# A change to a kernel

A Trainium2 kernel in raw Bass. Each change is traced through the code before it is run; then its result is given, and at the end why.

## The inputs

From the reference program:

~~~python
D_MODEL = 2048
BATCH = 1
SEQ = 256
DEPTH = 2
A_WIDTH = D_MODEL // 2
B_WIDTH = D_MODEL - A_WIDTH
A_GROUPS = 8
A_GROUP_DIM = A_WIDTH // A_GROUPS
CHUNK = 128
CONV_WIDTH = 3
ATTN_HEAD_DIM = 128
ATTN_HEADS = D_MODEL // ATTN_HEAD_DIM
DILATED_BRANCHES = ((128, 1), (512, 4), (2048, 16))
ATTN_BLOCK = 128
ROPE_THETA = 10000.0
FFN_DIM = 4 * D_MODEL
N_EVEN = (DEPTH + 1) // 2
N_ODD = DEPTH // 2
RMS_EPS = 1e-6
LN_EPS = 1e-5
ROPE_DIM = 64
Q_BLOCK = 128
NORM_EPS = 1e-6
NEG_INF = -1e30
DA_HEADS = 4
DA_QK_DIM = 64
DA_V_DIM = 128
DA_WIDTH = DA_HEADS * DA_V_DIM
DA_SUBLN_EPS = 1e-5
SW_HEADS = 16
SW_KV_HEADS = 2
SW_HEAD_DIM = 64
SW_WINDOW = 128
SW_WIDTH = SW_HEADS * SW_HEAD_DIM
SW_KV_WIDTH = SW_KV_HEADS * SW_HEAD_DIM
MLA_HEADS = 4
MLA_NOPE_DIM = 128
MLA_ROPE_DIM = 64
MLA_V_DIM = 128
MLA_Q_RANK = 512
MLA_KV_RANK = 512
MLA_WIDTH = MLA_HEADS * MLA_V_DIM
D_MIX = DA_WIDTH + SW_WIDTH + MLA_WIDTH
D_IN = 5952
_drawn_inputs = setup_inputs
def setup_inputs(seed=0):
    out = dict(first_inputs(seed))
    for name, value in second_inputs(seed + 1).items():
        if name != "x":
            out[name + "_2"] = value
    return out
def setup_inputs(seed=0):
    import zlib
    import numpy as np
    out = dict(_drawn_inputs(seed))
    spreads = {}
    factors = {'pre_norm_w_2': 3.189,
     'post_norm_w_2': 4.845,
     'diff_lambda_q1_2': 3.382,
     'diff_lambda_k1_2': 3.653,
     'diff_lambda_q2_2': 8.0,
     'diff_lambda_k2_2': 4.761,
     'diff_subln_w_2': 8.0,
     'sink_logits_2': 7.836,
     'mla_q_norm_w_2': 8.0,
     'mla_kv_norm_w_2': 8.0}
    for name, (base, spread) in spreads.items():
        noise = np.random.default_rng([zlib.crc32(name.encode()), seed]).standard_normal(out[name].shape)
        drawn = base * np.exp(spread * noise) if base else spread * noise
        out[name] = jnp.asarray(drawn.astype(out[name].dtype))
    for name, factor in factors.items():
        out[name] = (out[name] * factor).astype(out[name].dtype)
    return out
~~~

## The kernel

This version passes the check below. Parts that the changes do not touch are left out, as marked.

~~~python
import math
import numpy as np
import concourse.bass as bass
from concourse import mybir
from contextlib import ExitStack
F32 = mybir.dt.float32
F32R = mybir.dt.float32r
I32 = mybir.dt.int32
ACT = mybir.ActivationFunctionType
ALU = mybir.AluOpType
AXIS_X = mybir.AxisListType.X
P = 128
# ... lines 13 to 15 left out
KB = D // P
UNITS = 16
# ... lines 18 to 21 left out
DA_HEADS, SW_BLOCKS, MLA_HEADS = 4, 8, 4
N_MIX0 = 5 * A_BLOCKS
N_OUT = KB
N_MLP = FFN_QUARTERS * 2 * KB
N_QKV = 3 * HEADS
N_DA = 4 * DA_HEADS
N_KV = 4
N_SW = 2 * SW_BLOCKS
N_LATENT = 8
N_MLA = 2 * MLA_HEADS
N_LAYER2 = N_DA + N_KV + N_SW + N_LATENT + N_MLA + N_OUT
C_MIX0 = 0
C_OUT0 = C_MIX0 + N_MIX0
C_MLP0 = C_OUT0 + N_OUT
C_QKV = C_MLP0 + N_MLP
C_OUT1 = C_QKV + N_QKV
# ... lines 38 to 43 stand in the diff
LN_EPS = 1e-5
SUBLN_EPS = 1e-5
MASKED = -1e30
NORM_GROUPS = [(0, 1), (1, 1)] + [(b, 2) for b in range(2, KB, 2)]
STAT_AT, SPREAD_AT = 0, 6
LATE = 4
LATENT = 4
COLS = 3 * P
NORMS = 6
G_PRE = 0
G_POST = G_PRE + NORMS * KB
CONV = G_POST + NORMS * KB
Q_NORM = CONV + 3 * A_BLOCKS
KV_NORM = Q_NORM + LAYERS * LATENT
SUBLN = KV_NORM + LAYERS * LATENT
SINK = SUBLN + LAYERS
# ... lines 60 to 67 left out
def build(nc, stream, x_t, columns, lambdas, w_spatial, b_spatial, positions, tables, out):
    ctx = ExitStack()
    with ctx:
# ... lines 71 to 73 left out
        def sem(name):
            if name not in sems:
                sems[name] = ctx.enter_context(nc.semaphore(name))
            return sems[name]
        with nc.sbuf_tensor("raw", [P, 4, UNITS * P], F32) as raw:
            pass
        w_low = sb("w_low", [P, 4, UNITS * P], F32R)
        w_high = sb("w_high", [P, 4, UNITS * P], F32R)
        xs = sb("xs", [P, KB, 2, TOKENS], F32R)
        with nc.sbuf_tensor("x_squares", [P, KB, TOKENS], F32) as x_squares:
            pass
        inner = sb("inner", [P, KB, 2, TOKENS], F32R)
        h = sb("h", [P, KB, TOKENS])
        with nc.sbuf_tensor("branch", [P, KB, TOKENS], F32) as branch:
            pass
        with nc.sbuf_tensor("latent", [P, 2 * LATENT, 2, TOKENS], F32R) as latent:
# ... lines 90 to 135 left out
        def neg_max(bank, t=None):
            return small[:, 2 * bank:2 * bank + 2] if t is None else small[:, 2 * bank + t:2 * bank + t + 1]
        def denom(bank, t=None):
            return small[:, 4 + 2 * bank:6 + 2 * bank] if t is None else small[:, 4 + 2 * bank + t:5 + 2 * bank + t]
        def inverse(bank, t=None):
            return small[:, 8 + 2 * bank:10 + 2 * bank] if t is None else small[:, 8 + 2 * bank + t:9 + 2 * bank + t]
# ... lines 142 to 149 left out
        acc = [psum_bank(f"acc{i}") for i in range(4)]
# ... lines 151 to 153 left out
        landed = [sem(f"landed_{s}") for s in range(4)]
        high_ready, low_ready = sem("high_ready"), sem("low_ready")
        product_done, summed = sem("product_done"), sem("summed")
        def dyn(t, i):
            return t[:, i] if isinstance(i, int) else t[:, bass.ds(i, 1)].rearrange("p a b -> p (a b)")
        def dyn2(t, i, part):
            if isinstance(i, int):
                return t[:, i, part]
            return t[:, bass.ds(i, 1), part].rearrange("p a b -> p (a b)")
        def dyn_col(t, i):
            return t[:, i:i + 1] if isinstance(i, int) else t[:, bass.ds(i, 1)]
# ... lines 165 to 168 left out
        def at(value):
            return max(value, 0) if isinstance(value, int) else value
        block = ctx.enter_context(nc.Block())
        @block.sync
        def _(sp):
            def load(c, s):
                sp.dma_start(raw[:, s, :], stream[c] if isinstance(c, int)
                             else stream[bass.ds(c, 1)].rearrange("a p n -> (a p) n")).then_inc(landed[s], 16)
            sp.dma_start(col[:, :], columns).then_inc(sem("columns_landed"), 16)
            half = UNITS * P // 2
            for part in range(4):
                b = part * KB // 4
                sp.dma_start(h[:, b:b + KB // 4, :], x_t[:, b:b + KB // 4, :]).then_inc(sem(f"x_landed_{part}"), 16)
                if part == 0:
                    sp.dma_start(raw[:, 0, 0:half], stream[0, :, 0:half]).then_inc(sem("first_landed"), 16)
                if part == 1:
                    sp.dma_start(raw[:, 0, half:], stream[0, :, half:]).then_inc(landed[0], 16)
            for s in range(1, 4):
                load(s, s)
            sp.dma_start(consts[:, :], tables).then_inc(sem("tables_landed"), 16)
            sp.dma_start(spatial, w_spatial).then_inc(sem("spatial_landed"), 16)
# ... lines 190 to 196 stand in the diff
            for c in range(LOADED - LOADED % 4, LOADED):
                sp.wait_ge(product_done, c - 3)
                load(c, c % 4)
            for part in range(4):
                b = part * KB // 4
                sp.wait_ge(sem("h_ready"), KB * (NORMS - 1) + b + KB // 4)
                sp.dma_start(out[:, b:b + KB // 4, :], h[:, b:b + KB // 4, :]).then_inc(sem("out_written"), 16)
            sp.wait_ge(sem("out_written"), 4 * 16)
        @block.tensor
        def _(pe):
            def high_unit(s, kt, x):
# ... lines 208 to 216 stand in the diff
                first_of[0] = 0
                for kt in range(units):
                    if hooks and kt in hooks:
                        hooks[kt]()
                    if ready:
                        ready(kt)
                    high_unit(s, kt, x)
# ... lines 224 to 229 stand in the diff
                pe.wait_ge(high_ready, c + 1)
                pe.wait_ge(summed, c - 3)
                for kt in range(KB):
                    for part in range(2):
                        nc.tensor.matmul(whole, w_high[:, s, kt * P:(kt + 1) * P], x[:, kt, part, :],
                                         start=(kt == 0 and part == 0), stop=False)
                pe.wait_ge(low_ready, c + 1)
                for kt in range(KB):
                    mm = nc.tensor.matmul(whole, w_low[:, s, kt * P:(kt + 1) * P], x[:, kt, 0, :],
                                          start=False, stop=(kt == KB - 1))
                mm.then_inc(product_done, 1)
                pe.wait_ge(sem("square_added"), squares_post(m) + KB - 1)
                column_sums(sum_sq[:, :], True, False)
            def product_first(c, n):
                pe.wait_ge(high_ready, c + 3)
                pe.wait_ge(low_ready, c + 3)
                pe.wait_ge(summed, c - 1)
                pe.wait_ge(sem("xs_high"), KB * n + 1)
                for s in range(3):
                    nc.tensor.matmul(acc[s][:, 0:TOKENS], w_high[:, s, 0:P], xs[:, 0, 0, :], start=True, stop=False,
                                     skip_group_check=True)
                    low_unit(s, 0, xs, False)
                pe.wait_ge(sem("xs_ready"), KB * n + 1)
                for s in range(3):
                    nc.tensor.matmul(acc[s][:, TOKENS:], w_high[:, s, 0:P], xs[:, 0, 1, :], start=False, stop=False,
                                     skip_group_check=True)
                first_of[0] = None
                for kt in range(1, KB):
                    pe.wait_ge(sem("xs_ready"), KB * n + kt + 1)
                    for s in range(3):
                        high_unit(s, kt, xs)
                        mm = low_unit(s, kt, xs, kt == KB - 1)
                        if kt == KB - 1:
                            mm.then_inc(product_done, 1)
            def product_early(c, split0, late, order=None, hooks=None):
# ... lines 265 to 267 left out
                for s in range(3):
                    pe.wait_ge(high_ready, c + s + 1)
                    pe.wait_ge(summed, c + s - 3)
                    for i, kt in enumerate(order[:early]):
# ... lines 272 to 275 left out
                        high_unit(s, kt, inner)
                for s in range(3):
                    for i, kt in enumerate(order[early:]):
                        if s == 0:
                            pe.wait_ge(sem("inner_ready"), split0 + early + i + 1)
                        high_unit(s, kt, inner)
                    pe.wait_ge(low_ready, c + s + 1)
                    for kt in range(KB):
                        mm = low_unit(s, kt, inner, kt == KB - 1)
                    mm.then_inc(product_done, 1)
            def column_sums(part, first, last):
                for n in range(TB):
                    mm = nc.tensor.matmul(extra[:, TOKENS + n:TOKENS + n + 1], part[:, n * P:(n + 1) * P],
                                          ones[:, 0:1], start=(first and n == 0), stop=last, skip_group_check=True)
                return mm
            def sum_over_features(part, done):
                column_sums(part, True, True).then_inc(sem(done), 1)
            def spread(r):
                pe.wait_ge(sem("root_ready"), r + 1)
                for n in range(TB):
                    mm = nc.tensor.matmul(extra[:, n * P:(n + 1) * P], root_of[:, n:n + 1].to_broadcast([P, P]), ident,
                                          start=True, stop=True, skip_group_check=True)
                mm.then_inc(sem("spread_done"), 1)
# ... lines 299 to 306 left out
            def scores(u, bank, pairs, q_ready):
                q_ready()
                pe.wait_ge(sem("prob_t_ready"), at(u - 1))
                for (lo, hi, t0) in ((0, P, 0), (P, COLS, P)):
                    for i, (q, k) in enumerate(pairs):
                        mm = nc.tensor.matmul(score[bank][:, lo:hi], q[:, t0:t0 + P], k[:, 0:hi - lo],
                                              start=(i == 0), stop=(i == len(pairs) - 1))
                mm.then_inc(sem("scores_done"), 1)
            def turn_prob(u, bank, count=1):
                pe.wait_ge(sem("prob_ready"), u + count)
                for lo, to in ((0, 0), (P, P), (2 * P, 2 * P)):
                    mm = nc.tensor.transpose(score[bank][:, to:to + P], prob[:, bank, lo:lo + P], ident)
                mm.then_inc(sem("prob_turned"), count)
            def turn_value(v, o):
                pe.wait_ge(sem("v_scaled"), v + 1)
                pe.wait_ge(sem("out_read"), at(o))
                for n in range(TB):
                    mm = nc.tensor.transpose(head_out[:, TOKENS + n * P:TOKENS + (n + 1) * P],
                                             v_t[:, n * P:(n + 1) * P], ident)
                mm.then_inc(sem("v_turned"), 1)
            def weigh(u, bank, values, o, v=None, part=(0, P), count=1, last=True):
                pe.wait_ge(sem("prob_t_ready"), u + count)
                if v is not None:
                    pe.wait_ge(sem("v_ready"), v + 1)
                pe.wait_ge(sem("out_read"), at(o))
                a, b = part
                nc.tensor.matmul(head_out[a:b, 0:TOKENS], values[:, 0, a:b], prob_t[:, bank, 0:TOKENS],
                                 start=True, stop=False, skip_group_check=True)
                mm = nc.tensor.matmul(head_out[a:b, P:TOKENS], values[:, 1, a:b], prob_t[:, bank, TOKENS:COLS],
# ... lines 336 to 343 stand in the diff
                product(c0 + 3, 3, inner)
                with pe.Fori(1, KB // 4 - 1) as i:
                    for s in range(4):
                        product(c0 + 4 * i + s, s, inner)
                last_products(c0 + KB - 4, m)
            def mlp_section(c0, split0, n, r, m):
                def quarter(q, first, last):
                    c = c0 + 2 * KB * q
                    if first:
                        product_first(c, n)
                        product(c + 3, 3, xs, hooks={STAT_AT: lambda: stat_pre(n, n), SPREAD_AT: lambda: spread(r)})
                    with pe.Fori(int(first), KB // 4) as i:
                        for s in range(4):
                            product(c + 4 * i + s, s, xs)
                    c = c + KB
                    product_early(c, split0 + KB * q, LATE)
                    product(c + 3, 3, inner)
                    with pe.Fori(1, KB // 4 - int(last)) as i:
                        for s in range(4):
                            product(c + 4 * i + s, s, inner)
# ... lines 364 to 366 left out
                with pe.Fori(1, FFN_QUARTERS - 1) as q:
# ... lines 368 to 370 left out
            for part in range(2):
                if part:
                    pe.wait_ge(high_ready, 1)
# ... lines 374 to 376 left out
                pe.wait_ge(low_ready if part else sem("first_low"), 1)
                for kt in range(part * KB // 2, (part + 1) * KB // 2):
                    mm = low_unit(0, kt, xs, kt == KB - 1)
            mm.then_inc(product_done, 1)
# ... lines 381 to 387 left out
            def turn_av(j):
                pe.wait_ge(sem("av_gelu"), j + 1)
                pe.wait_ge(sem("av_copied"), at(j))
                for n in range(TB):
                    mm = nc.tensor.transpose(head_out[:, n * P:(n + 1) * P], (q_t, k_t)[j % 2][:, n * P:(n + 1) * P],
                                             ident)
                mm.then_inc(sem("av_turned"), 1)
# ... lines 395 to 398 left out
            def mix(j):
                pe.wait_ge(sem("av_staged"), j + 1)
                pe.wait_ge(sem("mix_read"), at(j))
                for n in range(TB):
                    mm = nc.tensor.matmul(head_out[:, n * P:(n + 1) * P], v_nat[:, n, :], dyn(spatial, j),
                                          start=True, stop=True, skip_group_check=True)
                mm.then_inc(sem("mix_done"), 1)
# ... lines 406 to 415 left out
            with pe.Fori(1, A_BLOCKS) as j:
# ... lines 417 to 419 left out
            mlp_section(C_MLP0, 16, 1, 2, 1)
# ... lines 421 to 425 left out
            def dilated(i, first):
                for g in range(4):
                    hd, c = 4 * i + g, C_QKV + 12 * i + 3 * g
# ... lines 429 to 450 left out
            with pe.Fori(1, HEADS // 4) as i:
# ... lines 452 to 458 left out
            mlp_section(C_MLP1, 96, 3, 6, 3)
            for l in range(LAYERS):
                c0, u0, o0, v0, r0 = C_LAYER2 + N_LAYER2 * l, 16 + 28 * l, 16 + 16 * l, 16 + 9 * l, 8 + 8 * l
# ... lines 462 to 499 left out
                with pe.Fori(2, DA_HEADS) as hd:
# ... lines 501 to 532 left out
                with pe.Fori(1, SW_BLOCKS // 2) as i:
                    window(i, False)
                def latent_stat(i):
                    pe.wait_ge(sem("latent_squared"), 2 * LATENT * l + i + 1)
                    pe.wait_ge(sem("scale_ready"), 9 + 7 * l + i // LATENT)
                    for n in range(TB):
                        mm = nc.tensor.matmul(extra[:, TOKENS + n:TOKENS + n + 1], latent_sq[:, i % 2, n * P:(n + 1) * P],
                                              ones[:, 0:1], start=(i % LATENT == 0 and n == 0),
                                              stop=(i % LATENT == LATENT - 1), skip_group_check=True)
                    mm.then_inc(sem("latent_counted"), 1)
# ... lines 543 to 552 left out
                def latent_products(c, s, hd):
                    s2 = (s + 2) % 4
                    where = [acc[s][:, 0:TOKENS], acc[s][:, TOKENS:], acc[s2][:, 0:TOKENS], acc[s2][:, TOKENS:]]
                    base = [0, LATENT, LATENT, 0]
                    pe.wait_ge(high_ready, c + 1)
                    pe.wait_ge(summed, c - 1 + int(hd == 0))
                    pe.wait_ge(sem("latent_ready"), 2 * LATENT * (l + 1))
                    for m in range(4):
                        for kt in range(LATENT):
                            w = w_high[:, s, (LATENT * m + kt) * P:(LATENT * m + kt + 1) * P]
                            for part in range(2):
                                nc.tensor.matmul(where[m], w, latent[:, base[m] + kt, part, :],
                                                 start=(m % 2 == 0 and kt == 0 and part == 0), stop=False,
                                                 skip_group_check=True)
                    pe.wait_ge(low_ready, c + 1)
                    for m in range(4):
                        for kt in range(LATENT):
                            w = w_low[:, s, (LATENT * m + kt) * P:(LATENT * m + kt + 1) * P]
                            mm = nc.tensor.matmul(where[m], w, latent[:, base[m] + kt, 0, :], start=False,
                                                  stop=(kt == LATENT - 1), skip_group_check=True)
                    mm.then_inc(product_done, 1)
# ... lines 574 to 586 left out
                    hooks = {6: lambda: mla_scores(hd - 1)} if hd else {
                        4: lambda: latent_stat(N_LATENT - 2), 12: lambda: latent_stat(N_LATENT - 1)}
                    if hd > 1:
                        hooks[2] = lambda: mla_weigh(hd - 2)
                    product(c + 2 * hd, (2 * hd) % 4, xs, hooks=hooks)
                    if hd == 0:
                        spread(r0 + 6)
                    latent_products(c + 2 * hd + 1, (2 * hd + 1) % 4, hd)
                    if hd:
                        mla_turns(hd - 1)
                hd = MLA_HEADS - 1
                out_section(c + N_MLA, 160 + KB * l, 2, 4 + l, hooks={
                    2: lambda: mla_weigh(hd - 1), 6: lambda: mla_scores(hd), 34: lambda: mla_turns(hd),
                    41: lambda: mla_weigh(hd)})
            stat_post(NORMS - 1, 23)
        @block.scalar
        def _(act):
            def high(c, s, units=UNITS):
                act.wait_ge(landed[s], (c - s) * 4 + 16)
                nc.scalar.activation(w_high[:, s, 0:units * P], raw[:, s, 0:units * P], ACT.Copy)\
# ... lines 607 to 617 stand in the diff
                nc.scalar.activation(sq[:, s % 2, :], src, ACT.Square).then_inc(sem("squared"), 1)
            def input_high(n, b):
                nc.scalar.activation(xs[:, b, 0, :], h[:, b, :], ACT.Copy,
                                     scale=column(G_PRE + KB * n + b)).then_inc(sem("xs_high"), 1)
            def norm_input(n, c):
                for b in range(KB):
# ... lines 624 to 631 stand in the diff
                    .then_inc(sem("gained"), 1)
            def out_section(c0, m, more=True):
                def one(i, s):
                    c = c0 + 4 * i + s
                    if more or not isinstance(i, int) or not s:
                        ahead(c, s)
                    square(dyn(branch, 4 * i + s), squares_post(m) + 4 * i + s, s,
                           lambda: act.wait_ge(summed, c + 1))
# ... lines 640 to 650 stand in the diff
                    for s in range(4):
                        one(i, s)
                for s in range(3):
                    one(KB // 4 - 1, s)
                last(KB - 1, 3)
            def split_high(src, b, s):
                act.wait_ge(sem("source_ready"), src + 1)
                nc.scalar.activation(dyn2(inner, b, 0), source[:, s, :], ACT.Copy).then_inc(sem("inner_high"), 1)
            def mlp_section(c0, src0, m, after_first=None):
                def quarter(q, first, last):
                    def up_four(i, first_four):
                        for s in range(4):
                            j = 4 * i + s
                            c = c0 + 2 * KB * q + j
                            if not (first_four and s == 0):
                                ahead(c, s)
                            split_high(src0 + KB * q + j, j, s % 2)
                    if first:
                        up_four(0, True)
                    with act.Fori(int(first), KB // 4) as i:
                        up_four(i, False)
                    def one(i, s):
                        b = 4 * i + s
                        c = c0 + 2 * KB * q + KB + b
                        ahead(c, s)
                        if last:
                            square(dyn(branch, b), squares_post(m) + b, s,
                                   lambda: act.wait_ge(sem("down_added"), 3 * KB * (m // 2) + 2 * KB + b + 1))
                            gain(m, b)
                    with act.Fori(0, KB // 4 - int(last)) as i:
                        for s in range(4):
                            one(i, s)
# ... lines 683 to 693 stand in the diff
                    after_first()
                with act.Fori(1, FFN_QUARTERS - 1) as q:
                    quarter(q, False, False)
                quarter(FFN_QUARTERS - 1, False, True)
            def swap(rot, c, s, half):
                act.wait_ge(summed, c + 1)
                act.wait_ge(sem("rot_sin"), at(rot))
                exchange(y[:, s % 2, :], half)
            def exchange(src, half):
                for a in range(0, P, half):
                    b = a + half if (a // half) % 2 == 0 else a - half
                    cp = nc.scalar.activation(swapped[a:a + half, :], src[b:b + half, :], ACT.Copy)
                cp.then_inc(sem("swapped_ready"), 1)
            def exp_scores(u, bank, sink=None):
                act.wait_ge(sem("negmax_ready"), u + 1)
                for t, (lo, hi) in enumerate(((0, P), (P, COLS))):
                    nc.scalar.activation(prob[:, bank, lo:hi], prob[:, bank, lo:hi], ACT.Exp,
                                         bias=neg_max(bank, t), accum_out=denom(bank, t)).then_inc(sem("exp_ready"), 1)
                if sink is not None:
                    nc.scalar.activation(exp_sink(bank), neg_max(bank), ACT.Exp, bias=sink)\
                        .then_inc(sem("sink_ready"), 1)
            def copy_prob(u, bank, count=1):
                act.wait_ge(sem("prob_turned"), u + count)
                nc.scalar.activation(prob_t[:, bank, :], score[bank][:, 0:COLS], ACT.Copy)\
                    .then_inc(sem("prob_t_ready"), count)
            def copy_value(v, to):
                act.wait_ge(sem("v_turned"), v + 1)
                nc.scalar.activation(to[:, :, :], head_out[:, TOKENS:].rearrange("p (n f) -> p n f", n=TB), ACT.Copy)\
                    .then_inc(sem("v_ready"), 1)
            act.wait_ge(sem("half_set"), 1)
            nc.scalar.activation(sq[:, 0, 0:TB], minus_half[:, :], ACT.Copy)
            act.wait_ge(sem("columns_landed"), 16)
            half = UNITS * P // 2
            for b in range(KB):
# ... lines 728 to 730 left out
                if b == 3:
                    act.wait_ge(sem("first_landed"), 16)
                    nc.scalar.activation(w_high[:, 0, 0:half], raw[:, 0, 0:half], ACT.Copy).then_inc(sem("first_high"), 1)
                if b == 7:
                    act.wait_ge(landed[0], 16)
                    nc.scalar.activation(w_high[:, 0, half:], raw[:, 0, half:], ACT.Copy).then_inc(high_ready, 1)
            high(1, 1)
            high(2, 2)
# ... lines 739 to 742 left out
            def copy_av(j):
                act.wait_ge(sem("av_turned"), j + 1)
                nc.scalar.activation(a_v[:, :, j * P:(j + 1) * P],
                                     head_out[:, 0:TOKENS].rearrange("p (n f) -> p n f", n=TB), ACT.Copy)\
# ... lines 747 to 776 left out
            with act.Fori(1, A_BLOCKS) as j:
                gating(j, False)
            out_section(C_OUT0, 0)
            norm_input(1, C_MLP0)
# ... lines 781 to 786 left out
            mlp_section(C_MLP0, 16, 1, tables_and_lambdas)
            norm_input(2, C_QKV)
            def head_high(hd):
                act.wait_ge(sem("head_done"), hd + 1)
                nc.scalar.activation(dyn2(inner, hd, 0), head_out[:, 0:TOKENS], ACT.Copy)\
                    .then_inc(sem("inner_high"), 1)
            def dilated(i, first):
                for g in range(4):
                    hd, c = 4 * i + g, C_QKV + 12 * i + 3 * g
# ... lines 796 to 810 left out
            with act.Fori(1, HEADS // 4) as i:
# ... lines 812 to 816 left out
            norm_input(3, C_MLP1)
            mlp_section(C_MLP1, 80, 3)
            for l in range(LAYERS):
                c0, u0, o0, v0 = C_LAYER2 + N_LAYER2 * l, 16 + 28 * l, 16 + 16 * l, 16 + 9 * l
# ... lines 821 to 850 left out
                with act.Fori(1, DA_HEADS) as hd:
# ... lines 852 to 882 left out
                with act.Fori(1, SW_BLOCKS // 2) as i:
                    window(i, False)
                c = c0 + N_DA + N_KV + N_SW
                for i in range(N_LATENT):
# ... lines 887 to 890 left out
                    nc.scalar.activation(latent[:, i, 0, :], scaled[:, i % 2, :], ACT.Copy,
# ... lines 892 to 899 left out
                for hd in range(MLA_HEADS):
# ... lines 901 to 907 left out
                    act.wait_ge(product_done, c + 2 * hd + 2)
                    act.wait_ge(sem("rot_sin"), rot0 + 18 + hd)
                    exchange(acc[(s + 3) % 4][:, TOKENS:], 32)
# ... lines 911 to 921 left out
        def _(pool):
            def add_squares(k0, stats=None, count=KB):
                pool.wait_ge(sem("squared"), k0 + 2)
                pool.wait_ge(sem("square_added"), k0)
                if stats is not None:
# ... lines 927 to 952 left out
                root(2 * m + 2)
            for l in range(LAYERS):
                add_squares(squares_post(3 + l), 4 + 5 * l, KB - 1)
                root(7 + 8 * l)
                add_squares(squares_pre(4 + l))
                for i in range(7):
                    root(8 + 8 * l + i)
            add_squares(squares_post(NORMS - 1), 14, KB - 1)
            root(23)
        @block.vector
        def _(dve):
            V = nc.vector
            def low(c, s, units=UNITS):
                dve.wait_ge(high_ready, c + 1)
                V.tensor_tensor(w_low[:, s, 0:units * P], raw[:, s, 0:units * P], w_high[:, s, 0:units * P],
# ... lines 968 to 982 stand in the diff
                                AXIS_X, ALU.add)\
                    .then_inc(summed, 1)
            def scale_by(to, c, s, scale, done):
                dve.wait_ge(summed, c + 1)
                V.tensor_tensor(to, y[:, s % 2, :], scale, ALU.mult).then_inc(sem(done), 1)
            def mean(r, count, eps, stat_sem, value):
                dve.wait_ge(sem(stat_sem), value)
                dve.wait_ge(sem("root_ready"), at(r))
                V.tensor_scalar(mean_of, extra[:, TOKENS:TOKENS + TB], 1.0 / count, eps, ALU.mult, ALU.add)\
                    .then_inc(sem("mean_ready"), 1)
            def scale_out(r, copied, to):
                dve.wait_ge(sem("spread_done"), r + 1)
                V.tensor_copy(to, extra[:, 0:TOKENS]).then_inc(sem("scale_ready"), 1)
                dve.wait_ge(sem("scale_ready"), copied + 1)
            def xs_low(n, b):
                dve.wait_ge(sem("xs_high"), KB * n + b + 1)
                V.scalar_tensor_tensor(out=xs[:, b, 1, :], in0=h[:, b, :], scalar=column(G_PRE + KB * n + b),
# ... lines 1000 to 1010 stand in the diff
                    scale = extra[:, 0:TOKENS].unsqueeze(1).to_broadcast([P, width, TOKENS])
                    stepped = score[i % 2][:, 0:width * TOKENS].rearrange("p (a t) -> p a t", a=width)
                    dve.wait_ge(sem("gained"), KB * m + b + width)
                    V.tensor_tensor(stepped, branch[:, b:b + width, :], scale, ALU.mult)\
                        .then_inc(sem("step_ready"), width)
                    if late:
                        xs_low(n, late.pop(0))
                    dve.wait_ge(sem("step_ready"), KB * m + b + width)
                    V.tensor_tensor(h[:, b:b + width, :], h[:, b:b + width, :], stepped, ALU.add)\
                        .then_inc(sem("h_ready"), width)
                    for i in late:
                        xs_low(n, i)
                    late = list(range(b, b + width)) if c is not None else []
                if c is not None:
                    dve.wait_ge(summed, c - 1)
                    V.tensor_copy(unused, acc[3][:, 0:TB]).then_inc(summed, 1)
                for i in late:
                    xs_low(n, i)
                if c is not None:
                    low(c + 3, 3)
            def norm_scale(r, sd, copied):
                mean(r, D, NORM_EPS, "stat_done", sd + 1)
                scale_out(r, copied, scale_pre[:, :])
            def split_low(split, b, s):
                dve.wait_ge(sem("inner_high"), split + 1)
                V.tensor_tensor(dyn2(inner, b, 1), source[:, s, :], dyn2(inner, b, 0), ALU.subtract)\
                    .then_inc(sem("inner_ready"), 1)
            def out_section(c0, more=True):
                def one(i, s):
                    c = c0 + 4 * i + s
                    sum_halves(c, s, dyn(branch, 4 * i + s))
                    if more or not isinstance(i, int) or not s:
                        ahead(c, s)
                with dve.Fori(0, KB // 4 - 1) as i:
                    for s in range(4):
# ... lines 1046 to 1051 stand in the diff
                        for s in range(4):
                            j = 4 * i + s
                            c = c0 + 2 * KB * q + j
                            up = up0 + KB * q + j
                            sum_halves(c, s)
                            scale_by(scaled[:, s % 2, :], c, s, scale_pre[:, :], "up_scaled")
                            dve.wait_ge(sem("up_scaled"), up + 1)
                            V.scalar_tensor_tensor(out=source[:, s % 2, :], in0=scaled[:, s % 2, :], scalar=0.0,
                                                   in1=scaled[:, s % 2, :], op0=ALU.max, op1=ALU.mult)\
                                .then_inc(sem("source_ready"), 1)
                            if not (first_four and s == 0):
                                ahead(c, s)
                            split_low(split0 + KB * q + j, j, s % 2)
                    if first:
                        up_four(0, True)
                    with dve.Fori(int(first), KB // 4) as i:
                        up_four(i, False)
                    def one(i, s):
                        b = 4 * i + s
                        c = c0 + 2 * KB * q + KB + b
                        if first:
                            sum_halves(c, s, dyn(branch, b))
                        else:
                            sum_halves(c, s)
                            dve.wait_ge(summed, c + 1)
                            V.tensor_tensor(dyn(branch, b), dyn(branch, b), y[:, s % 2, :], ALU.add)\
                                .then_inc(sem("down_added"), 1)
                        ahead(c, s)
                    with dve.Fori(0, KB // 4 - int(last)) as i:
                        for s in range(4):
                            one(i, s)
                    if last:
# ... lines 1084 to 1089 stand in the diff
                quarter(0, True, False)
                with dve.Fori(1, FFN_QUARTERS - 1) as q:
                    quarter(q, False, False)
                quarter(FFN_QUARTERS - 1, False, True)
            def rotate_cos(c, s, table):
                dve.wait_ge(summed, c + 1)
                V.tensor_tensor(scaled[:, 0, :], y[:, s % 2, :], table[:, 0, :], ALU.mult).then_inc(sem("rot_cos"), 1)
            def rotate(rot, cos, table, to, free):
                dve.wait_ge(sem("swapped_ready"), rot + 1)
                V.tensor_tensor(turned[:, :], swapped[:, :], table[:, 1, :], ALU.mult).then_inc(sem("rot_sin"), 1)
                dve.wait_ge(sem("rot_sin"), rot + 1)
                dve.wait_ge(sem("rot_cos"), cos + 1)
                free()
                V.tensor_tensor(to[:, :], scaled[:, 0, :], turned[:, :], ALU.add).then_inc(sem("rotated"), 1)
            def mask_max(u, bank, mask, scale, neg_sink=None):
                dve.wait_ge(sem("scores_done"), u + 1)
# ... lines 1106 to 1109 left out
                for t, (lo, hi) in enumerate(((0, P), (P, COLS))):
                    op = V.tensor_reduce(neg_max(bank, t), prob[:, bank, lo:hi], AXIS_X, ALU.max, negate=True)
                if neg_sink is not None:
# ... lines 1113 to 1116 left out
            def normalise(u, bank, sink=None):
                dve.wait_ge(sem("exp_ready"), 2 * u + 2)
                if sink is not None:
# ... lines 1120 to 1124 left out
                for t, (lo, hi) in enumerate(((0, P), (P, COLS))):
# ... lines 1126 to 1128 left out
            half = UNITS * P // 2
            for b in range(KB):
                xs_low(0, b)
                if b == 3:
                    dve.wait_ge(sem("first_high"), 1)
                    V.tensor_tensor(w_low[:, 0, 0:half], raw[:, 0, 0:half], w_high[:, 0, 0:half], ALU.subtract)\
                        .then_inc(sem("first_low"), 1)
                if b == 7:
                    dve.wait_ge(high_ready, 1)
                    V.tensor_tensor(w_low[:, 0, half:], raw[:, 0, half:], w_high[:, 0, half:], ALU.subtract)\
                        .then_inc(low_ready, 1)
            low(1, 1)
            low(2, 2)
            for part, to in enumerate((sum_sq, turned)):
# ... lines 1143 to 1160 left out
            def gating(j, first):
# ... lines 1162 to 1193 left out
                for n in range(TB):
                    src = a_v[:, n, :].rearrange("p (j f) -> p j f", f=P)
                    op = V.tensor_scalar(v_nat[:, n, :], dyn(src, j), av_moments[:, 2 * n:2 * n + 1],
                                         av_root[:, n:n + 1], ALU.subtract, ALU.mult)
# ... lines 1198 to 1218 left out
            with dve.Fori(1, A_BLOCKS) as j:
# ... lines 1220 to 1234 left out
            for i, (turn, shift) in enumerate(((0.25, math.pi / 2), (0.0, 0.0))):
                link(V.tensor_scalar(kr_t[:, :], kw_t[:, :], 1.0 / two_pi, turn, ALU.mult, ALU.add))
                link(V.tensor_scalar(kr_t[:, :], kr_t[:, :], round_to_int, None, ALU.add))
                link(V.tensor_scalar(kr_t[:, :], kr_t[:, :], round_to_int, None, ALU.subtract))
# ... lines 1239 to 1256 left out
            norm(0, 1, 1, C_MLP0)
            norm_scale(2, 1, 1)
            mlp_section(C_MLP0, 16, 0)
            norm(1, 2, 3, C_QKV)
            norm_scale(4, 2, 2)
            dve.wait_ge(sem("lam_exp_ready"), 1)
            link(V.tensor_tensor(lam, lam_exp[:, 0:2 * LAYERS:2], lam_exp[:, 1:2 * LAYERS:2], ALU.subtract))
# ... lines 1264 to 1274 left out
            def dilated(i, first):
                for g in range(4):
                    hd, c = 4 * i + g, C_QKV + 12 * i + 3 * g
# ... lines 1278 to 1298 left out
            def head_low_out(hd):
# ... lines 1300 to 1302 left out
                V.tensor_tensor(dyn2(inner, hd, 1), source[:, 0, :], dyn2(inner, hd, 0), ALU.subtract)\
                    .then_inc(sem("inner_ready"), 1)
            dilated(0, True)
            with dve.Fori(1, HEADS // 4) as i:
# ... lines 1307 to 1309 left out
            norm(2, 3, 5, C_MLP1)
            norm_scale(6, 3, 3)
            mlp_section(C_MLP1, 96, 64)
            for l in range(LAYERS):
                c0, u0, o0, v0, r0 = C_LAYER2 + N_LAYER2 * l, 16 + 28 * l, 16 + 16 * l, 16 + 9 * l, 8 + 8 * l
# ... lines 1315 to 1319 left out
                def gate_in(c, s, g):
                    if not isinstance(g, int) or g:
# ... lines 1322 to 1344 left out
                def combine(hd):
# ... lines 1346 to 1351 left out
                    for t, (lo, hi) in enumerate(((0, P), (P, COLS))):
# ... lines 1353 to 1355 left out
                    for t, (lo, hi) in enumerate(((0, P), (P, COLS))):
                        op = V.scalar_tensor_tensor(out=prob[:, 0, lo:hi], in0=prob[:, 0, lo:hi], scalar=inverse(0, t),
                                                    in1=prob[:, 1, lo:hi], op0=ALU.mult, op1=ALU.subtract)
# ... lines 1359 to 1392 left out
                with dve.Fori(1, DA_HEADS) as hd:
# ... lines 1394 to 1439 left out
                with dve.Fori(1, SW_BLOCKS // 2) as i:
                    window(i, False)
                c = c0 + N_DA + N_KV + N_SW
                for i in range(N_LATENT):
# ... lines 1444 to 1454 left out
                    V.scalar_tensor_tensor(out=latent[:, i, 1, :], in0=scaled[:, i % 2, :], scalar=latent_gain(l, i),
                                           in1=latent[:, i, 0, :], op0=ALU.mult, op1=ALU.subtract)\
# ... lines 1457 to 1469 left out
                for hd in range(MLA_HEADS):
# ... lines 1471 to 1487 left out
                    dve.wait_ge(product_done, c_u + 1)
                    dve.wait_ge(sem("swapped_ready"), rot0 + 19 + hd)
                    dve.wait_ge(sem("scores_done"), u0 + 24 + hd)
                    V.tensor_tensor(q_t[:, :], acc[s + 1][:, 0:TOKENS], scale_lat[:, 0, :], ALU.mult)
                    V.tensor_tensor(k_t[:, :], acc[s + 1][:, TOKENS:], scale_lat[:, 1, :], ALU.mult)\
# ... lines 1493 to 1495 left out
                    V.tensor_tensor(v_t[:, :], acc[s3][:, 0:TOKENS], scale_lat[:, 1, :], ALU.mult)\
                        .then_inc(sem("v_scaled"), 1)
                    V.tensor_tensor(scaled[:, 0, :], acc[s3][:, TOKENS:], rope_q[:, 0, :], ALU.mult).then_inc(summed, 1)
                    dve.wait_ge(summed, c_u + 1)
# ... lines 1500 to 1510 left out
def weight_stream(w_in_ab, w_out_ab, w_qkv, w_o, w_up, w_down, w_in_2, w_uq_2, w_ukv_2, w_out_2):
    stream = np.zeros((LOADED, P, UNITS, P), np.float32)
    at = [0]
    def put(columns):
        stream[at[0]] = columns.reshape(UNITS, P, P).transpose(1, 0, 2)
# ... lines 1516 to 1523 left out
        for part in (3, 4, 2, 0):
# ... lines 1525 to 1532 left out
        for part in range(3):
# ... lines 1534 to 1565 left out
    return stream.reshape(LOADED, P, UNITS * P)
def per_feature(sink_logits_2, gains_pre, gains_post, conv_w, q_norm, kv_norm, subln):
    col = np.zeros((P, N_COLS), np.float32)
    for i, g in enumerate(gains_pre):
        col[:, G_PRE + KB * i:G_PRE + KB * (i + 1)] = g.reshape(KB, P).T
    for i, g in enumerate(gains_post):
# ... lines 1572 to 1627 left out
~~~

## The check

Each version is built for the chip and then run in the instruction-level simulator with its race detector on. The run must end, and the outputs must be finite and agree with the reference within bounds. A version can fail by a data race, a semaphore race, a deadlock, NaN or inf, wrong values, a read of memory that it has not written, or a refusal by the build. The simulator fills memory that was never written with NaN and refuses most reads of bytes that still belong to an earlier tile.

## Change 1, to the kernel above

~~~diff
--- before.py
+++ after.py
@@ -38,6 +38,7 @@
 C_MLP1 = C_OUT1 + N_OUT
 C_LAYER2 = C_MLP1 + N_MLP
 CHUNKS = C_LAYER2 + LAYERS * N_LAYER2
+SECTIONS = (C_MLP0, C_QKV, C_MLP1, C_LAYER2, C_LAYER2 + N_LAYER2)
 AHEAD = 3
 LOADED = CHUNKS + AHEAD
 NORM_EPS = 1e-6
@@ -190,7 +191,20 @@
             sp.dma_start(bias_s, b_spatial).then_inc(sem("bias_landed"), 16)
             sp.dma_start(gate[:, :].bitcast(I32), positions).then_inc(sem("positions_landed"), 16)
             sp.dma_start(lam_vectors, lambdas).then_inc(sem("lambdas_landed"), 16)
-            with sp.Fori(1, LOADED // 4) as i:
+            group = 1
+            for m, c in enumerate(SECTIONS):
+                with sp.Fori(group, c // 4) as i:
+                    for s in range(4):
+                        sp.wait_ge(product_done, 4 * i + (s - 3))
+                        load(4 * i + s, s)
+                for s in range(4):
+                    if s == 2:
+                        sp.wait_ge(sem("low_passed"), m + 1)
+                    else:
+                        sp.wait_ge(product_done, c + s - 3)
+                    load(c + s, s)
+                group = c // 4 + 1
+            with sp.Fori(group, LOADED // 4) as i:
                 for s in range(4):
                     sp.wait_ge(product_done, 4 * i + (s - 3))
                     load(4 * i + s, s)
@@ -208,9 +222,9 @@
                 nc.tensor.matmul(acc[s][:, :], w_high[:, s, kt * P:(kt + 1) * P], x[:, kt, :, :],
                                  start=(kt == first_of[0]), stop=False, skip_group_check=True)
             first_of = [0]
-            def low_unit(s, kt, x, stop):
+            def low_unit(s, kt, x, stop, start=False):
                 return nc.tensor.matmul(acc[s][:, TOKENS:], w_low[:, s, kt * P:(kt + 1) * P], x[:, kt, 0, :],
-                                        start=False, stop=stop, skip_group_check=True)
+                                        start=start, stop=stop, skip_group_check=True)
             def product(c, s, x, units=UNITS, ready=None, hooks=None):
                 pe.wait_ge(high_ready, c + 1)
                 pe.wait_ge(summed, at(c - 3))
@@ -224,6 +238,16 @@
                 pe.wait_ge(low_ready, c + 1)
                 for kt in range(units):
                     mm = low_unit(s, kt, x, kt == units - 1)
+                mm.then_inc(product_done, 1)
+            def product_low_first(c, s, x):
+                pe.wait_ge(low_ready, c + 1)
+                pe.wait_ge(summed, c - 3)
+                for kt in range(KB):
+                    mm = low_unit(s, kt, x, False, start=(kt == 0))
+                mm.then_inc(sem("low_passed"), 1)
+                for kt in range(KB):
+                    mm = nc.tensor.matmul(acc[s][:, :], w_high[:, s, kt * P:(kt + 1) * P], x[:, kt, :, :],
+                                          start=False, stop=(kt == KB - 1), skip_group_check=True)
                 mm.then_inc(product_done, 1)
             def product_last(c, s, x, m):
                 whole = acc[s][:, 0:TOKENS]
@@ -336,8 +360,9 @@
                                       start=False, stop=True, skip_group_check=True)
                 mm.then_inc(sem("head_done"), 1)
             def last_products(c, m):
-                for s in range(3):
+                for s in range(2):
                     product(c + s, s, inner)
+                product_low_first(c + 2, 2, inner)
                 product_last(c + 3, 3, inner, m)
             def out_section(c0, split0, late, m, order=None, hooks=None):
                 product_early(c0, split0, late, order, hooks)
@@ -607,11 +632,6 @@
                     .then_inc(high_ready, 1)
             def ahead(c, s, units=UNITS):
                 high(c + AHEAD, (s + AHEAD) % 4, units)
-            def high_half(c, part):
-                act.wait_ge(landed[2], (c - 2) * 4 + 16)
-                a, b = part * UNITS * P // 2, (part + 1) * UNITS * P // 2
-                nc.scalar.activation(w_high[:, 2, a:b], raw[:, 2, a:b], ACT.Copy)\
-                    .then_inc(high_ready if part else sem("high_begun"), 1)
             def square(src, k, s, ready):
                 ready()
                 act.wait_ge(sem("square_added"), at(k - 1))
@@ -624,8 +644,7 @@
                     act.wait_ge(sem("h_ready"), KB * (n - 1) + b + 1)
                     input_high(n, b)
                     square(h[:, b, :], squares_pre(n) + b, b, lambda: None)
-                    if b == KB // 2:
-                        high(c + 3, 3)
+                high(c + 3, 3)
             def gain(m, b):
                 act.wait_ge(sem("squared"), squares_post(m) + b + 1)
                 nc.scalar.activation(dyn(branch, b), dyn(branch, b), ACT.Copy, scale=column(G_POST + KB * m + b))\
@@ -640,11 +659,9 @@
                     gain(m, 4 * i + s)
                 def last(b, s):
                     if more:
-                        high_half(c0 + b + AHEAD, 0)
+                        ahead(c0 + b, s)
                     square(acc[s][:, 0:TOKENS], squares_post(m) + b, s,
                            lambda: act.wait_ge(product_done, c0 + b + 1))
-                    if more:
-                        high_half(c0 + b + AHEAD, 1)
                     nc.scalar.activation(branch[:, b, :], acc[s][:, 0:TOKENS], ACT.Copy,
                                          scale=column(G_POST + KB * m + b)).then_inc(sem("gained"), 1)
                 with act.Fori(0, KB // 4 - 1) as i:
@@ -683,11 +700,9 @@
                     if last:
                         for s in range(3):
                             one(KB // 4 - 1, s)
-                        c = c0 + 2 * KB * q + 2 * KB - 1
-                        high_half(c + AHEAD, 0)
+                        ahead(c0 + 2 * KB * q + 2 * KB - 1, 3)
                         square(branch[:, KB - 1, :], squares_post(m) + KB - 1, 3,
                                lambda: act.wait_ge(sem("down_added"), 3 * KB * (m // 2) + 3 * KB))
-                        high_half(c + AHEAD, 1)
                         gain(m, KB - 1)
                 quarter(0, True, False)
                 if after_first:
@@ -968,15 +983,6 @@
                                 ALU.subtract).then_inc(low_ready, 1)
             def ahead(c, s, units=UNITS):
                 low(c + AHEAD, (s + AHEAD) % 4, units)
-            def low_half(c, m, part):
-                if part:
-                    dve.wait_ge(high_ready, c + 1)
-                else:
-                    dve.wait_ge(sem("high_begun"), m + 1)
-                a, b = part * UNITS * P // 2, (part + 1) * UNITS * P // 2
-                op = V.tensor_tensor(w_low[:, 2, a:b], raw[:, 2, a:b], w_high[:, 2, a:b], ALU.subtract)
-                if part:
-                    op.then_inc(low_ready, 1)
             def sum_halves(c, s, to=None):
                 dve.wait_ge(product_done, c + 1)
                 V.tensor_reduce(y[:, s % 2, :] if to is None else to, acc[s][:, :].rearrange("p (a t) -> p t a", a=2),
@@ -1000,11 +1006,7 @@
                                        in1=xs[:, b, 0, :], op0=ALU.mult, op1=ALU.subtract)\
                     .then_inc(sem("xs_ready"), 1)
             def norm(m, n, r, c):
-                if c is not None:
-                    low_half(c + 2, m, 0)
                 mean(r, D, NORM_EPS, "square_added", squares_post(m) + KB)
-                if c is not None:
-                    low_half(c + 2, m, 1)
                 dve.wait_ge(sem("spread_done"), r + 1)
                 late = []
                 for i, (b, width) in enumerate(NORM_GROUPS):
@@ -1046,6 +1048,8 @@
                         one(i, s)
                 for s in range(3):
                     one(KB // 4 - 1, s)
+                if more:
+                    ahead(c0 + KB - 1, 3)
             def mlp_section(c0, split0, up0):
                 def quarter(q, first, last):
                     def up_four(i, first_four):
@@ -1084,6 +1088,7 @@
                         for s in range(3):
                             one(KB // 4 - 1, s)
                         c = c0 + 2 * KB * q + 2 * KB - 1
+                        ahead(c, 3)
                         dve.wait_ge(product_done, c + 1)
                         V.tensor_tensor(branch[:, KB - 1, :], branch[:, KB - 1, :], acc[3][:, 0:TOKENS], ALU.add)\
                             .then_inc(sem("down_added"), 1)
~~~

### Trace

1. Hunks in order:
 - `SECTIONS` names five chunk indices.
 - SP: the load loop is split at each section. Slot 2 of a section's first group waits `low_passed`, a new semaphore.
 - PE: `low_unit` takes `start`. `product_low_first` is new and touches bank `acc[2]`, `w_low[:, 2]`, `w_high[:, 2]`, `low_passed` and `product_done`.
 - `last_products` uses it for its third chunk.
 - ACT: `high_half` and `high_begun` go. `norm_input` issues `high(c + 3, 3)` after its loop. `last` and the mlp tail use `ahead` once, before the square.
 - DVE: `low_half` goes. `norm` loses both halves. `out_section` and the mlp tail gain `ahead(..., 3)`.

2. Chunk arithmetic. With `A_BLOCKS` 8, `KB` 16 and `FFN_QUARTERS` 4, `C_MLP0` = 40+16 = 56, `C_QKV` = 56+128 = 184, `C_MLP1` = 184+48+16 = 248, `C_LAYER2` = 376. `N_LAYER2` = 16+4+16+8+8+16 = 68, giving 444, and two layers give `CHUNKS` = 512, `LOADED` = 515. All five sections divide by 4. SP loops groups 1..13, loads 56..59, sets `group` = 15, loops 15..45, loads 184..187, and so on. The last loop runs 112..127 and the tail loads 512..514. Each chunk is loaded once and in order, so `landed[s] >= (c - s) * 4 + 16` keeps its meaning: chunk 58 needs 56*4+16 = 240, which is 15 loads of slot 2.

3. May SP overwrite slot 2 before the old product ends? `raw` is opened and closed before `w_low` is allocated with the same size, so `raw[:, 2]` and `w_low[:, 2]` share bytes. For c = 56, chunk 58 replaces chunk 54. `out_section` on PE calls `last_products(c0 + KB - 4, m)` = (52, 0), so chunk 54 is `product_low_first(54, 2, inner)`. Its last `w_low` matmul carries `.then_inc(sem("low_passed"), 1)`. The Trainium skill (TensorE page) says matmuls start and end in program order, so that increment covers all sixteen low reads. DVE's write and ACT's earlier read of the slot lie behind `low_ready >= 55`. The remaining matmuls read `w_high`, which the DMA does not touch.

4. Does `low_passed` count match? The printed calls go with m = 0 for out0, 1 for mlp0, 2, 3, then 4+l. SP asks m+1 = 1..5 for sections 0..4, and the sixth increment has no waiter. The mlp call in `quarter` and the early out calls sit in left-out lines. The printed `last_products` signature and the old consumers fit one call per section. The only incrementing engine is PE, so no other increment can meet the wait.

5. The early load changes what `landed[2]` proves. It used to imply `product_done >= 55`; now it implies only the low pass. ACT's `high(58, 2)` writes `w_high[:, 2]` while the high matmuls of chunk 54 may still run. Does ACT wait elsewhere? In `out_section`, before `last(KB - 1, 3)`, `one(KB // 4 - 1, 2)` squares with `act.wait_ge(summed, c + 1)` where c = 54, so `summed >= 55`. DVE makes that increment after `dve.wait_ge(product_done, c + 1)`. Chunk 54 is therefore complete before `ahead(c0 + b, s)` = `high(55 + 3, 2)`. Queue order on ACT, which is strict FIFO, puts the write after the wait.

6. The same question in the mlp tail. `one(3, 2)` has `ahead` at chunk C-2 for slot 1, then a square waiting `down_added >= 3*KB*(m//2) + 2*KB + 15`. For m = 1 that is 47, and DVE's 47th increment is the add for b = 14 of the last quarter, made after `sum_halves` of chunk C-2. For m = 3 it is 95, after 48 of the first mlp. The new `ahead(c0 + 2*KB*q + 2*KB - 1, 3)` follows it. The write to `w_high[:, 2]` is again ordered.

7. PSUM in `product_low_first`. The first matmul has `start=True` on `acc[2][:, TOKENS:]`, 128 output partitions. By the Trainium skill's PSUM page this clears the bits of the whole 2 KiB bank in all four quadrants and sets them for columns 256..511. The first high matmul, `start=False` over columns 0..511, then overwrites 0..255 and adds on 256..511, element by element. Fifteen more accumulate. The columns hold high·x_high and low·x_high + high·x_low, as in `product`. Stale data in 0..255 is overwritten, not added. Bank reuse is behind `pe.wait_ge(summed, c - 3)`: for 54, `summed >= 51`, chunk 50 read.

8. `product_low_first` waits `low_ready >= c+1` and not `high_ready`. Are the `w_high` bytes ready? `low(c, s)` begins with `dve.wait_ge(high_ready, c + 1)` before its write and its `low_ready` increment, so the wait carries both. The `inner` operand was fully produced for the earlier products of the section.

9. Deadlock around a section. SP: chunk 56 needs `product_done >= 53`, 57 needs 54, 58 needs `low_passed >= 1`, 59 needs 56. PE reaches the low pass of 54 needing `low_ready` 55 and `summed` 51, both given before the new `ahead`. PE's `product_last` (55) needs `square_added` through fifteen squares, which ACT issues before `ahead`. ACT's `high(58)` needs only the load. DVE's `low(58, 2)` needs `high_ready >= 59`. No engine in that chain waits for something behind it. In the mlp DVE issues `ahead(c, 3)` before `product_done >= c + 1`; chunk c's weights were made in an earlier `ahead`, so PE proceeds.

10. Moved `high(c + 3, 3)`: ACT's loop needs `h_ready` through KB and pool's `square_added`. DVE's `norm` gives all `h_ready` before its own `low(c + 3, 3)`, which waits `high_ready >= c + 4`. PE's `product_first` needs only c+3, and `product(c + 3, ...)` with the `stat_pre` hook comes after. Pool's inner lines are left out; its printed waits look at `squared` and `square_added`. `landed[3]` proves `product_done >= c`, so slot 3 of `w_high` is free.

11. Waits lost with the halves. Old `high_ready >= c+3` inside `norm` also proved ACT's last square of `acc[3]` finished. DVE's later reads of that bank are `V.tensor_copy(unused, acc[3][:, 0:TB])`, preceded by `dve.wait_ge(sem("gained"), KB * m + b + width)`. For the last group this is 16(m+1), incremented by ACT's copy out of `acc[3]`, after the square. No DVE/ACT collision opens. `mean` keeps its own wait on `square_added`.

12. The last layer: `more` guards both new `ahead` calls in `out_section`, and `norm` has no chunk to prepare there. The final loads 512..514 wait on `product_done` 509..511, so slot 2 is safe. Operand kinds are those of `low_unit` and `high_unit`; no space is added.

13. Weighing: the riskiest new access is ACT's write of `w_high[:, 2]` after a load released at `low_passed`. It is closed by `act.wait_ge(summed, c + 1)` and by the `down_added` wait. The mixed overwrite and add in one matmul follows the bit rule. Left-out call sites remain the small doubt. The forecast is that the version passes.

Verdict before the run: it passes the check (chance of passing: 87 in 100).

### Result

The version passed the check. It also gave the right result on a Trainium2 chip.

## Why change 1 passed

A near version failed with a data race:

~~~text
RaceCondition: Single-core race (core 0)
WRITE(raw) without proper synchronization with prior op READ(w_low) which is PE instruction #9, but this WRITE is only synchronized with PE instructions through #0. The current op is SDMA packets on HWDGE queue of SP (qSPDynamicHW) engines 0,1,2,3,4,5,6,7,8,9,10,11,12,13,14,15 (#15 on engine 0).
Prior Instruction I-147 :  PE Matmult wait:S[first_low]>=1 out=[dt.float32@acc0_set+256:[[512, 128], [1, 256]]] in=[dt.float32r@xs_set:[[8192, 128], [1, 256]], dt.float32r@w_low_set:[[8192, 128], [1, 128]]] start_tensor_calc=False stop_tensor_calc=False tile_size=(128, 128) tile_position=(0, 0) 
[cut]
~~~

From that version to this one (the hunks that bear on the fault; 2 others are left out):

~~~diff
--- before.py
+++ after.py
@@ -191,10 +192,23 @@
             sp.dma_start(gate[:, :].bitcast(I32), positions).then_inc(sem("positions_landed"), 16)
             sp.dma_start(lam_vectors, lambdas).then_inc(sem("lambdas_landed"), 16)
-            with sp.Fori(1, LOADED // 4) as i:
+            group = 1
+            for m, c in enumerate(SECTIONS):
+                with sp.Fori(group, c // 4) as i:
+                    for s in range(4):
+                        sp.wait_ge(product_done, 4 * i + (s - 3))
+                        load(4 * i + s, s)
                 for s in range(4):
-                    sp.wait_ge(low_ready, 4 * i + (s - 3))
+                    if s == 2:
+                        sp.wait_ge(sem("low_passed"), m + 1)
+                    else:
+                        sp.wait_ge(product_done, c + s - 3)
+                    load(c + s, s)
+                group = c // 4 + 1
+            with sp.Fori(group, LOADED // 4) as i:
+                for s in range(4):
+                    sp.wait_ge(product_done, 4 * i + (s - 3))
                     load(4 * i + s, s)
             for c in range(LOADED - LOADED % 4, LOADED):
-                sp.wait_ge(low_ready, c - 3)
+                sp.wait_ge(product_done, c - 3)
                 load(c, c % 4)
             for part in range(4):
@@ -225,4 +239,14 @@
                 for kt in range(units):
                     mm = low_unit(s, kt, x, kt == units - 1)
+                mm.then_inc(product_done, 1)
+            def product_low_first(c, s, x):
+                pe.wait_ge(low_ready, c + 1)
+                pe.wait_ge(summed, c - 3)
+                for kt in range(KB):
+                    mm = low_unit(s, kt, x, False, start=(kt == 0))
+                mm.then_inc(sem("low_passed"), 1)
+                for kt in range(KB):
+                    mm = nc.tensor.matmul(acc[s][:, :], w_high[:, s, kt * P:(kt + 1) * P], x[:, kt, :, :],
+                                          start=False, stop=(kt == KB - 1), skip_group_check=True)
                 mm.then_inc(product_done, 1)
             def product_last(c, s, x, m):
@@ -337,6 +361,7 @@
                 mm.then_inc(sem("head_done"), 1)
             def last_products(c, m):
-                for s in range(3):
+                for s in range(2):
                     product(c + s, s, inner)
+                product_low_first(c + 2, 2, inner)
                 product_last(c + 3, 3, inner, m)
             def out_section(c0, split0, late, m, order=None, hooks=None):
@@ -604,6 +629,4 @@
             def high(c, s, units=UNITS):
                 act.wait_ge(landed[s], (c - s) * 4 + 16)
-                if not isinstance(c, int) or c > 3:
-                    act.wait_ge(product_done, c - 3)
                 nc.scalar.activation(w_high[:, s, 0:units * P], raw[:, s, 0:units * P], ACT.Copy)\
                     .then_inc(high_ready, 1)
~~~

The risky point is the early reload of slot 2. `raw` is opened and closed before `w_low` is allocated, so the two share bytes, and a DMA into `raw[:, s]` destroys low weights.

In the near version SP waited only for `low_ready`, which DVE raises when the low weights are written. At i = 1, s = 0 that wait was `low_ready >= 1`, and chunk 4 could land in slot 0 while PE still read chunk 0's low weights. The message names this pair: WRITE(raw) from SP's queue against a Matmult with `wait:S[first_low]>=1` that reads `w_low` into acc0+256.

Here ordinary loads wait for `product_done`, raised by the last matmul of a product, after all its low reads. Slot 2 at a section start waits for `low_passed`, raised by the last low matmul of `product_low_first`. The rule that matmuls start and end in program order is the Trainium skill's (TensorE page). The high matmuls still to come read `w_high` and `inner`, not `w_low`.

`landed[2]` then no longer proves the product complete, and this version's `high` has no `product_done` wait. Before `high(58, 2)`, ACT's square of chunk 54 waits `summed >= 55`, which DVE raises after `product_done >= 55`. In the mlp tail the `down_added` wait of b = 14 does the same.

The trace in hindsight. The forecast was right. Step 3 decided it: the bytes are shared and the last low read precedes the increment. Steps 5 and 6 close `w_high`; their values 55, 47 and 95 recount correctly.

Step 11 is false for the mlp sections: "incremented by ACT's copy out of `acc[3]`". There `gain(m, KB - 1)` scales `branch` in place, and ACT's last square reads `branch` as well; the copy from `acc[3]` belongs to `out_section`. Its conclusion stands.

Step 4's mlp call sites and step 10's pool lines are left out of the print; the pass settles both doubts for the simulator, and the correct chip run agrees in its result.

To carry over. When a DMA reload is released earlier than the end of a product, check that its semaphore follows the last read of every buffer sharing those bytes, not their write, and then find another wait for each buffer that the old landing had implied was free.
